# A change to a kernel

A Trainium2 kernel in raw Bass. Each change is traced through the code before it is run; then its result is given, and at the end why.

## The inputs

From the reference program:

~~~python
D_MODEL = 1024
BATCH = 1
SEQ = 512
DEPTH = 1
N_HEADS = 8
HEAD_DIM = 64
V_DIM = 2 * HEAD_DIM
ROPE_THETA = 10000.0
Q_BLOCK = 128
SSM_GROUP = 16
SSM_GROUPS = 32
SSM_WIDTH = SSM_GROUP * SSM_GROUPS
SSM_STATE = 64
DT_MIN = 0.001
DT_MAX = 0.1
D_FF = 2816
CONV_WIDTH = 3
EPS = 1e-6
QK_COLS = N_HEADS * 2 * HEAD_DIM
V_COLS = N_HEADS * V_DIM
GATE_COLS = 2 * D_MODEL
IN_COLS = 2 * QK_COLS + V_COLS + SSM_WIDTH + GATE_COLS
N_ATTN_HEADS = 8
ATTN_WIDTH = N_ATTN_HEADS * HEAD_DIM
DILATED_PATTERNS = ((128, 1), (512, 4), (2048, 16))
SPAN = 128
MAX_DILATION = 16
PAD_MULT = MAX_DILATION * SPAN
LRU_WIDTH = D_MODEL // 2
N_LRU_BLOCKS = 8
LRU_BLOCK = LRU_WIDTH // N_LRU_BLOCKS
CONV_WIDTH_2 = 4
LRU_C = 8.0
MIX_WIDTH = ATTN_WIDTH + LRU_WIDTH
IN_WIDTH = 3 * ATTN_WIDTH + 2 * LRU_WIDTH
D_FF_2 = 4 * D_MODEL
NORM_EPS = 1e-6
_drawn_inputs = setup_inputs
def setup_inputs(seed=0):
    out = dict(first_inputs(seed))
    for name, value in second_inputs(seed + 1).items():
        if name != "x":
            out[name + "_2"] = value
    return out
def setup_inputs(seed=0):
    import zlib
    import numpy as np
    out = dict(_drawn_inputs(seed))
    spreads = {}
    factors = {'q_norm_gain': 4.401,
     'k_norm_gain': 5.575,
     'lambda_q1': 64.0,
     'subln_gain': 3.762,
     'ssm_a_re': 64.0,
     'ssm_a_im': 32.296,
     'ssm_log_dt': 34.336,
     'ssm_b_re': 45.744,
     'ssm_b_im': 46.008,
     'ssm_c_re': 45.88,
     'ssm_c_im': 45.752,
     'b_glu': 49.986,
     'norm2_gain': 3.644,
     'conv_b': 3.052,
     'b_rgate_2': 64.0,
     'b_igate_2': 64.0,
     'mix_norm_pre_2': 7.285,
     'mix_norm_post_2': 8.0,
     'mlp_norm_pre_2': 8.0,
     'mlp_norm_post_2': 8.0,
     'conv_b_2': 8.0}
    for name, (base, spread) in spreads.items():
        noise = np.random.default_rng([zlib.crc32(name.encode()), seed]).standard_normal(out[name].shape)
        drawn = base * np.exp(spread * noise) if base else spread * noise
        out[name] = __import__('jax').numpy.asarray(drawn.astype(out[name].dtype))
    for name, factor in factors.items():
        out[name] = (out[name] * factor).astype(out[name].dtype)
    return out
~~~

## The kernel

This version passes the check below. Parts that the changes do not touch are left out, as marked.

~~~python
from contextlib import ExitStack
import concourse.bass as bass
from concourse import mybir
P = 128
T = 512
D = 1024
KT = D // P
HEADS = 8
QB = T // P
FF1 = 2816 // P
FF2 = 4096 // P
SSM_T = 512 // P
LANE_T = 2048 // P
# ... lines 14 to 16 left out
STEP = 8
NCH = T // STEP
GRP = 16
# ... lines 20 to 30 left out
SMALL = 221312
# ... lines 32 to 84 left out
for _n in UNITS:
# ... lines 86 to 92 left out
    TILES_AFTER.append(_o)
# ... lines 94 to 109 left out
def aux_order():
# ... lines 111 to 113 left out
    for h in range(HEADS + 2):
        g = h - 1
        if 0 <= g < HEADS:
            x.append(("vt", g))
            s += [("s", g, 0), ("s", g, 1)]
        if h >= 2:
            y.append(("pv", h - 2))
        if 0 <= g < HEADS:
            s += [("t", g, 0), ("t", g, 1)]
        if h < HEADS:
            x.append(("ssq_k", h))
        if h >= 2:
            y.append(("ssq_o", h - 2))
        if 0 <= g < HEADS:
            s += [("s", g, 2), ("s", g, 3)]
        if h < HEADS:
            x.append(("ssq_q", h))
# ... lines 131 to 133 left out
    for t in range(LRU_T):
        x.append(("rg", t))
        y.append(("ig", t))
    for j in range(PAIRS + 1):
        if j > 0:
            for i in (0, 2):
                s += [("p", j - 1, i), ("p", j - 1, i + 1), ("t2", j - 1, i), ("t2", j - 1, i + 1)]
            y.append(("pv2", j - 1))
        if j < PAIRS:
            x.append(("vt2", j))
# ... lines 144 to 148 left out
def build(nc, weights, x_dram, consts, rope, masks, params, ssm_b, ssm_c, lru_w, out):
    with ExitStack() as ctx:
        def sb(name, shape, dt=F32, scope=ctx):
            return scope.enter_context(nc.sbuf_tensor(name, shape, dt))
        def sem(name):
            return ctx.enter_context(nc.semaphore(name))
# ... lines 155 to 159 left out
        hid = sb("hid", [P, KT, T])
        with ExitStack() as s:
# ... lines 162 to 165 left out
        def small():
            at = SMALL
            for name, shape, dt, size in (("cst", [P, C_ROT], F32, 4 * C_ROT), ("msk", [P, N_MASK], BF16, 2 * N_MASK),
# ... lines 169 to 171 left out
                yield nc.alloc_sbuf_tensor_at(name, shape, dt, offset=at)
                at += -(-size // 32) * 32
        cst, msk, prm, lam_t, lcf, soft, blocks, gain_swapped, both = small()
        with ExitStack() as first:
            gates = sb("gates", [P, 16, T], scope=first)
            with ExitStack() as s:
                mix_lo_high = sb("mix_lo_high", [P, 4, T], F32R, scope=s)
            with ExitStack() as s:
                sq_lo = sb("sq_lo", [P, 3, T], F32R, scope=s)
            y5 = sb("y5", [P, SSM_T, T], scope=first)
            with ExitStack() as s:
                gt = sb("gt", [P, 2, LANE_T, STEP + 1, GRP], scope=s)
                toep = sb("toep", [P, 2 * LANE_T, P], scope=s)
                e_sb = sb("e_sb", [P, 2, LANE_T, P], scope=s)
                lane = sb("lane", [P, 24, LANE_T], scope=s)
                pw = sb("pw", [P, 2, STEP + 1, LANE_T], scope=s)
                m16 = sb("m16", [P, GRP], scope=s)
                skip = sb("skip", [P, SSM_T, GRP], scope=s)
            with ExitStack() as s:
                rtab = sb("rtab", [P, 2, T], scope=s)
                kq_raw = sb("kq_raw", [P, 2, T], scope=s)
                kq_rs = sb("kq_rs", [P, 3, T], scope=s)
                rope_a = sb("rope_a", [P, T], scope=s)
                kq_rot = sb("kq_rot", [P, 2, T], scope=s)
                kk = sb("kk", [P, 2, T], scope=s)
                qq = sb("qq", [P, 2, T], scope=s)
                v_raw = sb("v_raw", [P, T], scope=s)
                with ExitStack() as s2:
                    g_hi = sb("g_hi", [P, SSM_T, T], F32R, scope=s2)
                    g_lo = sb("g_lo", [P, SSM_T, T], F32R, scope=s2)
                    s_hi = sb("s_hi", [P, SSM_T, T], F32R, scope=s2)
                    s_lo = g_lo
                vv = sb("vv", [P, 2, QB, P], scope=s)
                pr = sb("pr", [P, 2, 2, T], scope=s)
                pa = sb("pa", [P, 2, T], scope=s)
                pt = sb("pt", [P, QB, T], scope=s)
            o_split = sb("o_split", [P, 15, T], F32R, scope=first)
            mix_hi = sb("mix_hi", [P, KT, T], F32R, scope=first)
            mix_lo_low = sb("mix_lo_low", [P, 4, T], F32R, scope=first)
        with ExitStack() as s:
            act_hi = sb("act_hi", [P, 2, CHUNK, T], F32R, scope=s)
            act_lo = sb("act_lo", [P, 2, CHUNK, T], F32R, scope=s)
            cnv = sb("cnv", [P, 2, 2, T], scope=s)
            hsrc = sb("hsrc", [P, 2, T], scope=s)
            cu = sb("cu", [P, 2, T], scope=s)
        acc = sb("acc", [P, KT, T])
        with ExitStack() as s:
            mx2_hi = sb("mx2_hi", [P, KT, T], F32R, scope=s)
            mx2_lo = sb("mx2_lo", [P, KT, T], F32R, scope=s)
            xc = sb("xc", [P, LRU_T, T], scope=s)
            tt = sb("tt", [P, LRU_T, T], scope=s)
            lru_b = sb("lru_b", [P, 2, LRU_T, P], scope=s)
            kk2 = sb("kk2", [P, 2, T], scope=s)
            qq2 = sb("qq2", [P, 2, T], scope=s)
            v_raw2 = sb("v_raw2", [P, T], scope=s)
            vv2 = sb("vv2", [P, QB, P], scope=s)
            prob2 = sb("prob2", [P, 6, T], scope=s)
            soft2 = sb("soft2", [P, 2, 8], scope=s)
        ra, ii = acc[:, 0:4], acc[:, 4:8]
        pr2 = prob2[:, 0:4].rearrange("p (n c) t -> p n c t", c=2)
        pt2 = [a.rearrange("p c (b q) -> p c b q", q=P) for a in (prob2[:, 4:6], acc[:, 4:6])]
        with ExitStack() as s:
            act2_hi = sb("act2_hi", [P, 2, CHUNK, T], F32R, scope=s)
            act2_lo = sb("act2_lo", [P, 2, CHUNK, T], F32R, scope=s)
            rel = sb("rel", [P, T], scope=s)
            rstd_sq = sb("rstd_sq", [P, T], scope=s)
            nrm_t = sb("nrm_t", [P, T], scope=s)
        sq_sum = {n: rstd_sq if n == 5 else rstd for n in range(1, 7)}
        a5_hi, a5_lo = act2_lo[:, 1], act2_lo[:, 0]
        b_in = gates[:, 4:6, :].rearrange("p a t -> p (a t)").rearrange("p (s r m) -> p s r m", r=2, m=P)
        c_in = gates[:, 6:8, :]
        u_rows = pairs[:].rearrange("p a t -> p (a t)").rearrange("p (g c) -> p g c", c=NCH)
        mag_t = gates[:, 6:8, :].rearrange("p a t -> p (a t)").rearrange("p (n c) -> p n c", c=NCH)
        b_lane = hid[:, 4:6, :]
        c_eff = hid[:, 6, :].rearrange("p (r n c) -> p r n c", r=2, c=GRP)
        b_eff = hid[:, 7, :].rearrange("p (r n c) -> p r n c", r=2, c=GRP)
        turn_t = y5[:].rearrange("p a t -> p (a t)").rearrange("p (r n c) -> p r n c", r=2, c=NCH)
        e_lane = toep[:].rearrange("p (r n) m -> p r n m", r=2)
        gt_flat = gt[:].rearrange("p r n d c -> p (r n d c)")
        toep_flat = toep[:].rearrange("p g m -> p (g m)")
        e_flat = e_sb[:].rearrange("p r n m -> p (r n m)")
# ... lines 253 to 259 stand in the diff
        ones_first = gates[:, 2, 0:P]
        sq_first = gates[:, 8:16, :]
        sq_hi = [pairs_r[:, 2], pairs_r[:, 3], pairs_r[:, 0]]
        sq_full = nrm[:, 1]
        u_dram = nc.dram_tensor("u_dram", (2 * LANE_T, GRP, STEP, NCH), F32).ap()
        k_dram = nc.dram_tensor("k_dram", (2 * LANE_T, GRP, P), F32).ap()
        o_last = pairs_r[:, 2]
        o_slots = [0, 1, 2, 3, 4, 5, 7, 8, 9, 14, 10, 11, 12, 13, 6, None]
        def o_half(h, low):
            slot = o_slots[2 * h + low]
            return o_last if slot is None else o_split[:, slot]
        def mix_lo(m):
            return mix_lo_low[:, m] if m < 4 else mix_lo_high[:, m - 4]
        def mix(m):
            return gates[:, 8 + m]
        def psum(name, shape):
            return ctx.enter_context(nc.psum_tensor(name, shape, F32))
        pg = [psum(f"pg{b}", [P, T]) for b in range(2)]
        px, py = psum("px", [P, T]), psum("py", [P, T])
        ps = [psum(f"ps{b}", [P, 2, T]) for b in range(2)]
        w_landed = [sem(f"w_landed{s}") for s in range(RING)]
        hi_done = sem("hi_done")
        lo_in = [sem(f"lo_in{s}") for s in range(RING)]
        tile_done = sem("tile_done")
        pg_free = [sem(f"pg_free{b}") for b in range(2)]
        px_full, px_free = sem("px_full"), sem("px_free")
        py_full, py_free = sem("py_full"), sem("py_free")
        ps_full, ps_free = sem("ps_full"), [sem(f"ps_free{b}") for b in range(2)]
        src_done, xhi_done, xlo_done = sem("src_done"), sem("xhi_done"), sem("xlo_done")
        x_landed = [sem(f"x_landed{n}") for n in range(4)]
        m_landed = sem("m_landed")
        c_landed, p_landed, s_landed, r_landed, l_landed, x2_landed = (
            sem(n) for n in ("c_landed", "p_landed", "s_landed", "r_landed", "l_landed", "x2_landed"))
        stored = sem("stored")
        sum_high, sum_low = sem("sum_high"), sem("sum_low")
# ... lines 295 to 302 stand in the diff
        sums_low, blocks_made = [sem("k_low"), sem("q_low"), sem("o_low")], sem("blocks_made")
        gelu_done, gate_done = sem("gelu_done"), sem("gate_done")
        act_c, dve_c = sem("act_c"), sem("dve_c")
        roped, maxed, combed, o_sq, o_done = (sem(n) for n in ("roped", "maxed", "combed", "o_sq", "o_done"))
        rs_k, rs_q, rs_o = sem("rs_k"), sem("rs_q"), sem("rs_o")
        cnv_act, silu_done, res_done = sem("cnv_act"), sem("silu_done"), sem("res_done")
        fin_mul, fin_pe, fin_act, fin_pool, fin_done = (sem(n) for n in ("fin_mul", "fin_pe", "fin_act", "fin_pool", "fin_done"))
        half_sum, half_ln = sem("half_sum"), sem("half_ln")
        xc_act, xc_done, la_done, tt_dve, tt_act, lru_h = (sem(n) for n in ("xc_act", "xc_done", "la_done", "tt_dve", "tt_act", "lru_h"))
        pv2_hi, cnv_done, gelu2_done, acc_done = sem("pv2_hi"), sem("cnv_done"), sem("gelu2_done"), sem("acc_done")
        ident = cst[:, C_ID:C_ID + P]
        ones = cst[:, C_ONES:C_ONES + P]
        block_ones = cst[:, C_BLK:C_BLK + P]
        mult = cst[:, C_MULT:C_MULT + T]
        ident_b = msk[:, M_ID:M_ID + P]
        def par(name, i=0):
            a, w = PARAMS[name]
            return prm[:, a + i:a + i + 1]
        def pars(name):
            a, w = PARAMS[name]
            return prm[:, a:a + w]
        def cc(i):
            return cst[:, i:i + 1]
        def lows(u):
# ... lines 327 to 338 left out
        halves = [slice(0, HALF), slice(HALF, T)]
# ... lines 340 to 345 left out
        def _(sp):
            for n in range(4):
                sp.dma_start(hid[:, 2 * n:2 * n + 2], x_dram[:, 2 * n:2 * n + 2]).then_inc(x_landed[n], 16)
# ... lines 349 to 368 left out
            for t in range(SSM_T):
                evacuated(sp, ("u", t))
                sp.dma_start(u_dram.rearrange("g i s c -> (g i) (s c)")[P * t:P * t + P], hid[:, t]).then_inc(u_out, 16)
# ... lines 372 to 374 left out
            for r in range(STEP):
                sp.dma_start(u_rows[GRP * r:GRP * r + GRP], u_dram[:, :, STEP - 1 - r, :].rearrange("g i c -> i g c"))\
# ... lines 377 to 379 left out
            sp.wait_ge(kt_made, 1)
            sp.dma_start(k_dram.rearrange("(s j) i m -> (j i) s m", j=STEP), kt).then_inc(k_out, 16)
            sp.wait_ge(toep_zero, 1)
            sp.wait_ge(k_out, 16)
            for r in range(STEP):
                sp.dma_start(toep[GRP * r:GRP * r + GRP, :, GRP * (STEP - 1 - r):P],
                             k_dram[:, :, 0:GRP * (r + 1)].rearrange("g i m -> i g m")).then_inc(k_in, 16)
# ... lines 387 to 412 left out
            for half, cols in enumerate(halves):
                for k in FIN_ORDER:
# ... lines 415 to 420 left out
                    sp.dma_start(out[:, k, cols], hid[:, k, cols]).then_inc(stored, 16)
            sp.wait_ge(stored, 16 * 2 * KT)
        @block.gpsimd
        def _(pool):
# ... lines 425 to 431 left out
            pool.memset(toep[:], 0.0).then_inc(toep_zero, 1)
            for v in range(11, len(UNITS)):
                lo(v, v % RING)
            for half, cols in enumerate(halves):
                for k in range(ON_PE, ON_PE + ON_POOL):
                    pool.wait_ge(fin_mul, KT * half + FIN_ORDER.index(k) + 1)
                    pool.tensor_tensor(hid[:, k, cols], hid[:, k, cols], acc[:, k, cols], ALU.add).then_inc(fin_pool, 1)
        @block.tensor
        def _(pe):
# ... lines 441 to 533 left out
            def into_turns(half):
                for r in range(2):
                    bank = flat(s_use((("er", half), r)))
                    pe.wait_ge(e_made, r + 1)
                    for n in range(LANE_T // 2):
                        last = pe.transpose(bank[:, P * n:P * n + P], e_lane[:, r, LANE_T // 2 * half + n, :], ident)
                    last.then_inc(ps_full, 1)
            def chunk_inputs():
                ps_read(pe, (("er", 1), 0))
                ps_read(pe, (("er", 1), 1))
                pe.wait_ge(u_in, 16 * STEP)
                for r in range(2):
                    bank = flat(s_use(("e", r)))
                    for n in range(LANE_T):
                        for h in range(2):
                            last = pe.matmul(bank[64 * h:64 * h + 64, NCH * n:NCH * n + NCH],
                                             e_sb[:, r, n, 64 * h:64 * h + 64], u_rows[:, 2 * n + h, :], start=True, stop=True)
                    last.then_inc(ps_full, 1)
            def kernels():
                x_use("kt")
                pe.wait_ge(g_made, 1)
                for t in range(SSM_T):
                    for r in range(2):
                        for q in range(4):
                            n = 4 * t + q
                            last = pe.matmul(px[32 * q:32 * q + 32, P * t:P * t + P], b_lane[:, r, 32 * n:32 * n + 32],
                                             gt[:, r, n, 0:STEP, :].rearrange("p d c -> p (d c)"), start=r == 0, stop=r == 1)
                last.then_inc(px_full, 1)
# ... lines 562 to 580 stand in the diff
                ps_read(pe, ("y", half))
                for step in range(STEP):
                    last = pe.transpose(flat(bank)[:, P * step:P * step + P], y_tok[half][:, step, :], ident)
                last.then_inc(ps_full, 1)
            behind = {2: [lambda: into_turns(0)], 3: [lambda: into_turns(1)], 4: [kernels], 5: [chunk_inputs],
                      10: [lambda: chunk_outputs(0), lambda: chunk_outputs(1)],
                      11: [lambda: output_turns(0), lambda: output_turns(1)]}
            first_pair()
            input_turns()
            for t in range(2, SSM_T):
                named(("u", t), XH, XL)
            for n, g in enumerate(GATES_FIRST):
                named(("gate", g), XH, XL)
                for step in behind.get(n, ()):
                    step()
            def scores(h, i):
                bank, w = s_use(("s", h, i)), P * (i + 1)
                pe.wait_ge(roped, 2 * h + 2)
                for c in range(2):
                    r = slice(64 * c, 64 * c + 64)
                    pe.matmul(bank[:, c, 0:w], qq[r, h % 2, P * i:P * i + P], kk[r, h % 2, 0:w], start=True, stop=False)
                for c in range(2):
                    last = pe.matmul(bank[:, c, P * i:w], ident_b, msk[:, M_TRI:M_TRI + P], start=False, stop=True)
                last.then_inc(ps_full, 1)
# ... lines 605 to 723 left out
            def last_sum(half, part):
                cols = halves[half]
                if part == 0:
# ... lines 727 to 731 left out
                    pe.matmul(sum_bank[half][:, cols], ones, sq_sum[6][:, cols], start=True, stop=False)
                else:
                    pe.wait_ge(sq_done, KT * 5 + KT + half)
                    pe.matmul(sum_bank[half][:, cols], ones, sqr[:, (KT - 1) % 2, cols], start=False, stop=True)                        .then_inc(half_sum, 1)
            def last_unit(name):
# ... lines 737 to 739 left out
                for half, cols in enumerate(halves):
                    bank = last_bank[half]
                    for k in range(KT):
# ... lines 743 to 745 left out
                        xh, xl = act2_hi[:, 1, k, cols], act2_lo[:, 1, k, cols]
                        pe.matmul(bank[:, cols], wh, xh, start=k == 0, stop=False)
                        pe.matmul(bank[:, cols], wh, xl, start=False, stop=False)
                        last = pe.matmul(bank[:, cols], wl, xh, start=False, stop=k == KT - 1)
# ... lines 750 to 782 left out
            def scores2(j, i):
                bank, w = s_use(("p", j, i)), P * (i + 1)
                for c in range(2):
                    r = slice(64 * c, 64 * c + 64)
# ... lines 787 to 797 left out
            def values2(j, i):
# ... lines 799 to 801 left out
                for b in range(i + 1):
                    for c in range(2):
                        r = slice(64 * c, 64 * c + 64)
# ... lines 805 to 861 left out
            def residual(k, half):
# ... lines 863 to 868 left out
                pe.matmul(fin_banks[half][k][:, halves[half]], ident, hid[:, k, halves[half]], start=True, stop=False)
# ... lines 870 to 886 left out
        def _(act):
            sent = {}
            def put(ins, s):
                ins.then_inc(s, 1)
                sent[s.name] = sent.get(s.name, 0) + 1
                return sent[s.name]
            def hi(u):
# ... lines 894 to 899 left out
                act.activation(w_hi[:, s], w_raw[:, s], ACT.Copy)
                put(act.activation(w_lo[:, s], w_raw[:, s], ACT.Copy, scale=-1.0), hi_done)
# ... lines 902 to 912 left out
            def split_hi(group, k, dst, src):
                act.wait_ge(src_done, SRC[group] + k + 1)
                put(act.activation(dst, src, ACT.Copy), xhi_done)
# ... lines 916 to 921 left out
            def high_of_sum(n):
                act.wait_ge(sq_read, adds_until(n + 1))
                put(act.activation(pairs_r[:, 2], sq_sum[n][:], ACT.Copy), sum_high)
# ... lines 925 to 934 left out
            for k in range(KT):
                act.wait_ge(x_landed[k // 2], 16)
                put(act.activation(sq_first[:, k], hid[:, k], ACT.Square), sq_done)
# ... lines 938 to 940 left out
            put(act.activation(w_hi[:, 0], w_raw[:, 0], ACT.Copy), hi_done)
# ... lines 942 to 944 left out
            put(act.activation(w_hi[:, 1], w_raw[:, 1], ACT.Copy), hi_second)
# ... lines 946 to 948 left out
            for k in range(KT):
                split_hi("norm1", k, x_hi[:, k], nrm[:, k % 2])
                if k in (0, 2, 4):
                    u = k // 2 + 1
                    put(act.activation(w_lo[:, u], w_raw[:, u], ACT.Copy, scale=-1.0), hi_done)
                if k in (1, 3):
                    u = k // 2 + 2
                    act.wait_ge(w_landed[u], 16)
                    act.activation(w_hi[:, u], w_raw[:, u], ACT.Copy)
# ... lines 958 to 965 left out
            for t in range(SSM_T):
                if t > 0:
                    ahead(("u", t))
                a = done(("u", t))
                free(act.activation(hid[:, t].rearrange("p (s c) -> p s c", c=NCH), a.rearrange("p (c s) -> p s c", s=STEP),
                                    ACT.Copy), ("u", t))
                if t == 1:
                    for r in range(2):
                        act.activation(b_lane[:, r], ps_ready(act, ("bt", r))[:, 0, :], ACT.Copy)\
                            .then_inc(ps_free[SUSE[("bt", r)] % 2], 1)
            act.activation(blocks[:, 0], ones, ACT.Copy)
            act.activation(blocks[:, 1], block_ones, ACT.Copy).then_inc(blocks_made, 1)
            def gate(g):
                ahead(("gate", g))
                free(act.activation(gates[:, g], done(("gate", g)), ACT.Sigmoid), ("gate", g))
            for n, g in enumerate(GATES_FIRST):
                gate(g)
                if n in (2, 3):
                    for r in range(2):
                        use = (("er", n - 2), r)
                        act.activation(e_sb[:, r, LANE_T // 2 * (n - 2):LANE_T // 2 * (n - 1), :].rearrange("p n m -> p (n m)"),
                                       ps_ready(act, use)[:].rearrange("p a t -> p (a t)"), ACT.Copy)\
                            .then_inc(ps_free[SUSE[use] % 2], 1)
# ... lines 989 to 994 stand in the diff
                        bank = ps_ready(act, use)
                        for h in range(2):
                            ins = act.activation(y_tok[half].rearrange("p s (w h c) -> p h w s c", h=2, c=GRP)[:, h],
                                                 bank[:, h, :].rearrange("p (w s c) -> p w s c", s=STEP, c=GRP), ACT.Copy)
                        ins.then_inc(ps_free[SUSE[use] % 2], 1)
                if n == 11:
                    for half in range(2):
                        use = ("yt", half)
                        bank = ps_ready(act, use)
                        for t in range(2):
                            ins = act.activation(y5[:, 2 * half + t].rearrange("p (c s) -> p s c", s=STEP),
                                                 bank[:].rearrange("p a t -> p (a t)").rearrange("p (s a c) -> p a s c", s=STEP, c=NCH)[:, t],
                                                 ACT.Gelu_apprx_tanh)
                        ins.then_inc(ps_free[SUSE[use] % 2], 1)
            ps_read(act, ("yt", 0))
            ps_read(act, ("yt", 1))
            for t in range(SSM_T):
                put(act.activation(g_hi[:, t], y5[:, t], ACT.Copy), xhi_done)
            act.dma_start(rtab[:], rope).then_inc(r_landed, 16)
            def exps(use, dst, w, i, negmax, sums):
                act.wait_ge(maxed, EXPS[use] + 1)
                bank = ps_ready(act, use)
                for c in range(2):
# ... lines 1018 to 1024 left out
            def turned(h, i):
                w = P * (i + 1)
                bank = ps_ready(act, ("t", h, i))
                act.activation(pt[:, 0:i + 1, P * i:w], bank[:, 0, 0:w].rearrange("p (j q) -> p j q", q=P), ACT.Copy)\
                    .then_inc(ps_free[SUSE[("t", h, i)] % 2], 1)
            def kq_out(h, name, n, gain):
# ... lines 1031 to 1034 left out
                free(act.activation(kq_raw[:, n], a, ACT.Copy), (name, h))
# ... lines 1036 to 1045 left out
            def glu(m):
# ... lines 1047 to 1049 left out
                free(act.activation(hid[:, m], a, ACT.Sigmoid, bias=par("b_glu", m)), ("glu", m))
            def late_gate(g):
                free(act.activation(gates[:, g], done(("gate", g)), ACT.Copy), ("gate", g))
# ... lines 1053 to 1055 left out
            free(act.activation(v_raw[:], done(("v", 0)), ACT.Copy), ("v", 0))
# ... lines 1057 to 1068 left out
            def o_high(h):
# ... lines 1070 to 1072 left out
                put(act.activation(o_half(h, 0), hid[:, h], ACT.Copy), xhi_done)
            for h in range(1, HEADS + 2):
# ... lines 1075 to 1079 left out
                if attends:
                    px_ready(("vt", g))
                    act.activation(vv[:, g % 2], px[:].rearrange("p (j d) -> p j d", d=P), ACT.Copy).then_inc(px_free, 1)
# ... lines 1083 to 1093 left out
                if h >= 2:
                    py_ready(("pv", h - 2))
                    put(act.activation(sq_hi[2] if h <= HEADS else nrm[:, 0], py[:], ACT.Square), o_sq)
                    act.activation(hid[:, h - 2], py[:], ACT.Copy).then_inc(py_free, 1)
# ... lines 1098 to 1116 left out
                if h < HEADS:
                    ahead(("v", h))
                    free(act.activation(v_raw[:], done(("v", h)), ACT.Copy), ("v", h))
# ... lines 1120 to 1126 left out
            for g in GATES_LAST:
                evacuated(act, ("gate", g))
                act.activation(gates[:, g], gates[:, g], ACT.Sigmoid).then_inc(gate_done, 1)
            for m in range(KT):
                ahead(("attn", m))
                if m >= 2:
                    if m == 2:
                        act.wait_ge(xlo_done, SPLIT["o"] + KT)
                    act.dma_start(hid[:, m - 2], x_dram[:, m - 2]).then_inc(x2_landed, 16)
                split_hi("mix", m, mix_hi[:, m], mix(m))
                if m >= KT - 2:
                    act.dma_start(hid[:, m], x_dram[:, m]).then_inc(x2_landed, 16)
            ln_and_exp()
            for m in range(KT):
                ahead(("out", m))
                evacuated(act, ("out", m))
                square(2, m, hid[:, m])
# ... lines 1144 to 1148 left out
            for kind, c in order:
# ... lines 1150 to 1169 left out
                else:
                    if (kind, c) == order[-1]:
                        ln_and_exp()
                    for m in range(KT):
                        ahead(("down", c, m))
                        if (kind, c) == order[-1]:
                            evacuated(act, ("down", c, m))
                            square(3, m, hid[:, m])
# ... lines 1178 to 1194 left out
            def turned2(j, i):
                w = P * (i + 1)
                bank = ps_ready(act, ("t2", j, i))
                act.activation(pt2[i % 2][:, :, 0:i + 1, :], bank[:, :, 0:w].rearrange("p c (b q) -> p c b q", q=P), ACT.Copy)\
# ... lines 1199 to 1204 left out
            def values2(j):
                px_ready(("vt2", j))
                act.activation(vv2[:], px[:].rearrange("p (b d) -> p b d", d=P), ACT.Copy).then_inc(px_free, 1)
            for j in range(PAIRS + 1):
# ... lines 1209 to 1241 left out
                if g >= 0:
                    py_ready(("pv2", g))
                    put(act.activation(mx2_hi[:, g], py[:], ACT.Copy), pv2_hi)
# ... lines 1245 to 1249 left out
            for m in range(KT):
                ahead(("out2", m))
                put(act.activation(x_hi[:, m], hid[:, m], ACT.Copy, scale=par("mlp_pre", m)), xhi_done)
                a = done(("out2", m))
                square(4, m, a)
                put(act.activation(a5_hi[:, m], a, ACT.Copy, scale=both[:, m:m + 1]), xhi_done)
                free(act.activation(acc[:, m], a, ACT.Copy), ("out2", m))
# ... lines 1257 to 1259 left out
            for k in range(KT):
                act.wait_ge(res_done, k + 1)
                put(act.activation(x_hi[:, k], hid[:, k], ACT.Copy, scale=par("mlp_pre", k)), xhi_done)
            order = ffn_order(FF2)
            for kind, c in order:
                a, b = chunks_of(FF2)[c]
                if kind == "up":
                    if c >= 2:
                        act.wait_ge(tile_done, TILE[("down2", c - 2, KT - 1)] + 1)
                    for i in range(a, b):
# ... lines 1270 to 1276 left out
                        if 0 <= i - 2 < KT:
                            square(5, i - 2, hid[:, i - 2])
# ... lines 1279 to 1282 left out
                else:
                    if (kind, c) == order[-1]:
                        ln_and_exp()
                    for m in range(KT):
                        ahead(("down2", c, m))
                        if c == 0:
                            free(act.activation(acc[:, m], done(("down2", c, m)), ACT.Copy), ("down2", c, m))
# ... lines 1290 to 1292 left out
            for half, cols in enumerate(halves):
                act.wait_ge(acc_done, half + 1)
                act.wait_ge(sq_read, adds_until(6) + KT - 3)
                put(act.activation(sqr[:, (KT - 1) % 2, cols], acc[:, KT - 1, cols], ACT.Square), sq_done)
                act.wait_ge(half_sum, half + 1)
                act.activation(rstd[:, cols], sum_bank[half][:, cols], ACT.Ln, bias=cc(C_EPS), scale=1.0 / D).then_inc(half_ln, 1)
                act.wait_ge(half_ln, half + 1)
                put(act.activation(sum_bank[half][:, cols], rstd[:, cols], ACT.Exp, scale=-0.5), rstd_ready)
            for half, cols in enumerate(halves):
                for k in range(ON_PE):
                    act.wait_ge(fin_pe, ON_PE * half + k + 1)
                    act.activation(hid[:, k, cols], fin_banks[half][k][:, cols], ACT.Copy).then_inc(fin_act, 1)
        @block.vector
        def _(dve):
            sent = {}
            def put(ins, s):
                ins.then_inc(s, 1)
                sent[s.name] = sent.get(s.name, 0) + 1
                dve.wait_ge(s, sent[s.name])
# ... lines 1312 to 1319 left out
            def tt_(out_, a, b, op=ALU.mult):
                return dve.tensor_tensor(out_, a, b, op)
# ... lines 1322 to 1325 left out
            def split_lo(n, dst, src, hi_):
                dve.wait_ge(xhi_done, n + 1)
                put(tt_(dst, src, hi_.bitcast(F32), ALU.subtract), xlo_done)
# ... lines 1329 to 1334 left out
            def low_of_sum(n):
                dve.wait_ge(sum_high, SPLIT_SUMS.index(n) + 1)
                put(tt_(pairs_r[:, 3], sq_sum[n][:], pairs_r[:, 2].bitcast(F32), ALU.subtract), sum_low)
            def scaled(group, m, gain, n, last=KT - 1):
                put(ts(nrm[:, m % 2], hid[:, m], par(gain, m), ALU.mult), src_done)
                for k in ([m - 1] if m > 0 else []) + ([m] if m == last else []):
                    if k == last:
                        low_of_sum(n)
                    split_lo(SPLIT[group] + k, x_lo[:, k], nrm[:, k % 2], x_hi[:, k])
# ... lines 1344 to 1361 left out
            link(ts(L(L_N), L(L_N), BIG, ALU.subtract))
# ... lines 1363 to 1367 left out
            dve.tensor_tensor(w_lo[:, 0], w_raw[:, 0], w_hi[:, 0].bitcast(F32), ALU.subtract).then_inc(lo_first, 1)
            root_ready(1)
            for k in range(KT + 1):
                if k < KT:
                    put(stt(nrm[:, k % 2], hid[:, k], par("norm1", k), rstd[:]), src_done)
# ... lines 1373 to 1401 left out
            link(tt_(L(L_T1), L(L_T1), L(L_T2), ALU.subtract))
# ... lines 1403 to 1408 left out
            def square_of(c, n, qc, qn):
# ... lines 1410 to 1412 left out
                tt_(L(qc), L(qc), L(L_T3), ALU.subtract)
# ... lines 1414 to 1419 left out
            for n in (1, 2, 4):
                def top(i):
                    return pw[:, i, n:n + 1, :].broadcast_to([P, n, LANE_T])
                low_re, low_im = pw[:, 0, 1:n + 1], pw[:, 1, 1:n + 1]
                t0 = gt_flat[:, 0:n * LANE_T].rearrange("p (d n) -> p d n", n=LANE_T)
                t1 = gt_flat[:, P:P + n * LANE_T].rearrange("p (d n) -> p d n", n=LANE_T)
# ... lines 1426 to 1429 left out
                tt_(pw[:, 0, n + 1:2 * n + 1], pw[:, 0, n + 1:2 * n + 1], t0, ALU.subtract)
                link(tt_(pw[:, 1, n + 1:2 * n + 1], pw[:, 1, n + 1:2 * n + 1], t1, ALU.add))
            def powers(i, d):
                return pw[:, i, 0:d].rearrange("p d (n o) -> p n d o", o=1).broadcast_to([P, LANE_T, d, GRP])
            def spread(a, d):
                return a.rearrange("p n (o c) -> p n o c", o=1).broadcast_to([P, LANE_T, d, GRP])
            def narrow(wide):
                return wide.rearrange("p r (n h c) -> p r n h c", h=2, c=GRP)
# ... lines 1438 to 1443 left out
            e_re, e_im = (e_lane[:, r].rearrange("p n (d c) -> p n d c", c=GRP) for r in range(2))
            e_t = gt_flat[:, 0:LANE_T * P].rearrange("p (n d c) -> p n d c", n=LANE_T, c=GRP)
            put(times(e_re, e_t, powers(0, STEP), spread(b_eff[:, 0], STEP), powers(1, STEP), spread(b_eff[:, 1], STEP),
                      ALU.subtract), e_made)
            put(times(e_im, e_t, powers(0, STEP), spread(b_eff[:, 1], STEP), powers(1, STEP), spread(b_eff[:, 0], STEP),
                      ALU.add), e_made)
            c_wide = narrow(c_in)
            c_raw = gt_flat[:, 0:T].rearrange("p (r n c) -> p r n c", r=2, c=GRP)
            c_t = gt_flat[:, T:2 * T].rearrange("p (r n c) -> p r n c", r=2, c=GRP)
            def scalar(i):
                return lane[:, i, :].rearrange("p (n o) -> p n o", o=1).broadcast_to([P, LANE_T, GRP])
# ... lines 1455 to 1461 left out
            tt_(c_eff[:, 0], c_eff[:, 0], c_t[:, 0], ALU.subtract)
            link(stt(c_eff[:, 1], c_eff[:, 1], -1.0, c_t[:, 1], ALU.mult, ALU.subtract))
            for half in range(2):
                lanes_of = slice(LANE_T // 2 * half, LANE_T // 2 * (half + 1))
                g_re, g_im = gt[:, 0, lanes_of], gt[:, 1, lanes_of]
                g_t = y5[:].rearrange("p a t -> p (a t)")[:, 0:LANE_T // 2 * (STEP + 1) * GRP]\
                    .rearrange("p (n d c) -> p n d c", d=STEP + 1, c=GRP)
                w_re, w_im = (powers(r, STEP + 1)[:, lanes_of] for r in range(2))
                c_re, c_im = (spread(c_eff[:, r], STEP + 1)[:, lanes_of] for r in range(2))
                link(times(g_re, g_t, w_re, c_re, w_im, c_im, ALU.add))
                last = times(g_im, g_t, w_re, c_im, w_im, c_re, ALU.subtract)
                if half == 0:
                    link(last)
                else:
                    put(last, g_made)
# ... lines 1477 to 1483 left out
            for k in range(6):
                n = 1 << k
                def at_n(i):
                    return lane[:, i, :].rearrange("p (t o) -> p t o", o=1).broadcast_to([P, LANE_T, n])
                old_c, old_s = turn_t[:, 0, :, 0:n], turn_t[:, 1, :, 0:n]
                new_c, new_s = turn_t[:, 0, :, n:2 * n], turn_t[:, 1, :, n:2 * n]
                t0 = gates[:, 4, 0:LANE_T * n].rearrange("p (t n) -> p t n", n=n)
                t1 = gates[:, 5, 0:LANE_T * n].rearrange("p (t n) -> p t n", n=n)
# ... lines 1492 to 1495 left out
                tt_(new_c, new_c, t0, ALU.subtract)
# ... lines 1497 to 1500 left out
                if k == 3:
                    link(dve.tensor_reduce(m16[:], ident.rearrange("p (j c) -> p c j", c=GRP), AX.X, ALU.add))
                    link(tt_(skip[:], m16[:].rearrange("p (o c) -> p o c", o=1).broadcast_to([P, SSM_T, GRP]),
                             pars("ssm_d").rearrange("p (s o) -> p s o", o=1).broadcast_to([P, SSM_T, GRP])))
                    px_read(dve, "kt")
                    put(tt_(kt[:, :, 0:GRP], kt[:, :, 0:GRP], skip[:], ALU.add), kt_made)
            link(tt_(L(L_M8), L(L_MAG), L(L_MAG)))
            link(tt_(L(L_M8), L(L_M8), L(L_M8)))
            link(tt_(L(L_M8), L(L_M8), L(L_M8)))
            link(dve.tensor_copy(mag_t, lane[:, L_M8, :].rearrange("p (n o) -> p n o", o=1).broadcast_to([P, LANE_T, NCH])))
            link(dve.memset(mag_t[:, :, 0:1], 0.0))
            def lanes(bank):
                return bank[:].rearrange("p a t -> p (a t)").rearrange("p (n c) -> p n c", c=NCH)
            co, si = turn_t[:, 0], turn_t[:, 1]
            ps_ready(dve, ("e", 1))
            in_re, in_im = (lanes(ps_ready(dve, ("e", r))) for r in range(2))
            tt_(vz[:, 0], in_re, co)
            tt_(v_m[:, 1], in_re, si).then_inc(ps_free[0], 1)
            tt_(vz[:, 1], in_im, co)
            tt_(v_m[:, 0], in_im, si).then_inc(ps_free[1], 1)
            ps_read(dve, ("e", 0))
            ps_read(dve, ("e", 1))
            tt_(vz[:, 0], vz[:, 0], v_m[:, 0], ALU.add)
            link(tt_(vz[:, 1], vz[:, 1], v_m[:, 1], ALU.subtract))
            for r in range(2):
                flow = vz[:, r].rearrange("p n c -> p (n c)")
                last = dve.tensor_tensor_scan(flow, mag_t.rearrange("p n c -> p (n c)"), flow, 0.0, ALU.mult, ALU.add)
            put(last, scanned)
            tt_(v_m[:, 0], vz[:, 0], co)
            link(tt_(v_m[:, 1], vz[:, 1], co))
            tt_(vz[:, 0], vz[:, 0], si)
# ... lines 1532 to 1539 stand in the diff
            link(ts(lam_t[:, 6:7], par("subln"), 1.0 - LAM_INIT, ALU.mult))
            dve.wait_ge(lane_act, 4)
            link(ts(lcf[:, 2], lcf[:, 1], 2.0, ALU.add))
            link(dve.reciprocal(lcf[:, 2], lcf[:, 2]))
            link(tt_(lcf[:, 2], lcf[:, 2], lcf[:, 1]))
            link(tt_(lcf[:, 3], lcf[:, 2], lcf[:, 2]))
            link(ts(lcf[:, 4], lcf[:, 3], 1.0 / 17, ALU.mult))
            for n in (15, 13, 11, 9, 7, 5, 3):
                link(stt(lcf[:, 4], lcf[:, 4], 1.0 / n, lcf[:, 3], ALU.add, ALU.mult))
            link(stt(lcf[:, 4], lcf[:, 4], 1.0, lcf[:, 2], ALU.add, ALU.mult))
            link(ts(lcf[:, 5], pars("lru"), -1.0, ALU.mult, 0.0, ALU.max))
            link(stt(lcf[:, 5], lcf[:, 4], 2.0, lcf[:, 5], ALU.mult, ALU.add))
            link(ts(lcf[:, 6], lcf[:, 5], 8.0, ALU.mult))
            link(ts(lcf[:, 7], lcf[:, 5], -8.0, ALU.mult))
            for t in range(SSM_T):
                split_lo(SPLIT["g"] + t, g_lo[:, t], y5[:, t], g_hi[:, t])
            for m in range(SSM_T):
                evacuated(dve, ("glu", m))
                put(tt_(y5[:, m], y5[:, m], hid[:, m]), src_done)
            for m in range(SSM_T):
                split_lo(SPLIT["s"] + m, s_lo[:, m], y5[:, m], s_hi[:, m])
            def maximum(use, w, i, s):
                bank = ps_ready(dve, use)
                put(dve.tensor_reduce(s[:, i % 2, 0:2], bank[:, :, 0:w], AX.X, ALU.max, negate=True), maxed)
# ... lines 1564 to 1579 left out
            def o_low(h):
                split_lo(SPLIT["o"] + h, o_half(h, 1), hid[:, h], o_half(h, 0))
            def sums_rest(h, n, src):
                link(tt_(sq_full, src, src))
                put(tt_(sq_lo[:, n], sq_full, sq_hi[n].bitcast(F32), ALU.subtract), sums_low[n])
# ... lines 1585 to 1587 left out
            def o_rest(h):
                py_read(dve, ("pv", h))
                sums_rest(h, 2, hid[:, h])
# ... lines 1591 to 1598 left out
            def ssm_out(n):
                for m in (2 * n, 2 * n + 1):
                    free(tt_(mix(m), done(("ssm", m)), gates[:, 8 + m]), ("ssm", m))
# ... lines 1602 to 1612 left out
            for h in range(1, HEADS + 2):
# ... lines 1614 to 1637 left out
                if h >= 2:
                    py_read(dve, ("pv", h - 2))
                    dve.wait_ge(rs_o, h - 1)
                    put(stt(hid[:, h - 2], hid[:, h - 2], lam_t[:, 6:7], kq_rs[:, 2]), o_done)
# ... lines 1642 to 1655 left out
            for m in range(KT + 1):
                if m < KT:
                    if m in GATES_LAST:
                        dve.wait_ge(gate_done, m - GATES_LAST[0] + 1)
                    free(tt_(nrm[:, m % 2], done(("attn", m)), gates[:, m]), ("attn", m))
# ... lines 1661 to 1665 left out
            for m in range(KT):
                free(tt_(hid[:, m], hid[:, m], done(("out", m)), ALU.add), ("out", m))
# ... lines 1668 to 1681 left out
            for kind, c in order:
# ... lines 1683 to 1699 left out
                else:
                    for m in range(KT):
                        if c > 0:
                            evacuated(dve, ("down", c - 1, m))
                        free(tt_(hid[:, m], hid[:, m], done(("down", c, m)), ALU.add), ("down", c, m))
# ... lines 1705 to 1754 left out
            for j in range(1, PAIRS + 1):
# ... lines 1756 to 1789 left out
                if g >= 0:
                    dve.wait_ge(pv2_hi, g + 1)
                    tt_(mx2_lo[:, g], py[:], mx2_hi[:, g].bitcast(F32), ALU.subtract).then_inc(py_free, 1)
                    py_read(dve, ("pv2", g))
            def gained_lo(n, dst, src, gain, hi_):
                dve.wait_ge(xhi_done, n + 1)
                put(stt(dst, src, gain, hi_.bitcast(F32), ALU.mult, ALU.subtract), xlo_done)
            for m in range(KT):
                gained_lo(SPLIT["early"] + 2 * m, x_lo[:, m], hid[:, m], par("mlp_pre", m), x_hi[:, m])
# ... lines 1799 to 1806 left out
            def norm4_lo(k):
                gained_lo(SPLIT["norm4"] + k, x_lo[:, k], hid[:, k], par("mlp_pre", k), x_hi[:, k])
            for m in range(KT):
                link(stt(nrm_t[:], acc[:, m], par("mix_post", m), rstd[:]))
                put(tt_(hid[:, m], hid[:, m], nrm_t[:], ALU.add), res_done)
# ... lines 1812 to 1850 left out
            def last_tile(half):
                name, cols = ("down2", 3, KT - 1), halves[half]
                dve.wait_ge(tile_done, TILE[name] + 1 + half)
                put(tt_(acc[:, KT - 1, cols], acc[:, KT - 1, cols], last_bank[half][:, cols], ALU.add), acc_done)
            last_tile(0)
            for half, cols in enumerate(halves):
                root_ready(6 + half)
                for n, k in enumerate(FIN_ORDER):
                    put(stt(acc[:, k, cols], acc[:, k, cols], par("mlp_post", k), sum_bank[half][:, cols]), fin_mul)
                    if (half, n) == (0, 0):
                        last_tile(1)
                put(tt_(hid[:, KT - 1, cols], hid[:, KT - 1, cols], acc[:, KT - 1, cols], ALU.add), fin_done)
# ... lines 1863 to 1911 left out
def _parameters(i):
    import numpy as np
    def cols(a):
        return np.asarray(a).reshape(-1, P).T
    def lanes(a):
        return np.asarray(a).reshape(LANE_T, P).T
# ... lines 1918 to 1920 left out
    parts = {
        "norm1": cols(i["norm1_gain"][0]), "norm2": cols(i["norm2_gain"][0]),
        "mix_pre": cols(i["mix_norm_pre_2"][0]), "mix_post": cols(i["mix_norm_post_2"][0]),
        "mlp_pre": cols(i["mlp_norm_pre_2"][0]), "mlp_post": cols(i["mlp_norm_post_2"][0]),
        "qg": cols(np.tile(i["q_norm_gain"][0], 2)), "kg": cols(np.tile(i["k_norm_gain"][0], 2)),
        "subln": cols(i["subln_gain"][0]), "lam": lam,
        "cw": np.concatenate([cols(i["conv_w"][0][j]) for j in range(3)], axis=1), "cb": cols(i["conv_b"][0]),
        "b_glu": cols(i["b_glu"][0]), "ssm_d": cols(i["ssm_d"][0]),
        "a_re": lanes(i["ssm_a_re"][0]), "a_im": lanes(i["ssm_a_im"][0]),
        "log_dt": lanes(np.repeat(i["ssm_log_dt"][0], 64)),
        "cw2": np.concatenate([cols(i["conv_w_2"][0][j]) for j in range(4)], axis=1), "cb2": cols(i["conv_b_2"][0]),
        "b_r": cols(i["b_rgate_2"][0]), "b_i": cols(i["b_igate_2"][0]), "lru": cols(i["lru_lambda_2"][0]),
# ... lines 1933 to 1937 left out
    c = np.zeros((P, 2, LANE_T, 32), np.float32)
# ... lines 1939 to 1948 left out
    return out, b, c.reshape(P, 2, LANE_T * 32), lru
def kernel(**inputs):
# ... lines 1951 to 1961 left out
    args = [nc.dram_tensor(n, a.shape, mybir.dt.from_np(a.dtype), kind="ExternalInput").ap() for n, a in arrays.items()]
    args.append(nc.dram_tensor("out", (P, KT, T), F32, kind="ExternalOutput").ap())
# ... lines 1964 to 1966 left out
~~~

## The check

Each version is built for the chip and then run in the instruction-level simulator with its race detector on. The run must end, and the outputs must be finite and agree with the reference within bounds. A version can fail by a data race, a semaphore race, a deadlock, NaN or inf, wrong values, a read of memory that it has not written, or a refusal by the build. The simulator fills memory that was never written with NaN and refuses most reads of bytes that still belong to an earlier tile.

## Change 1, to the kernel above

~~~diff
--- before.py
+++ after.py
@@ -253,7 +253,9 @@
         vz = e_flat[:, 0:2 * LANE_T * NCH].rearrange("p (r n c) -> p r n c", r=2, c=NCH)
         v_m = e_flat[:, 2 * LANE_T * NCH:4 * LANE_T * NCH].rearrange("p (r n c) -> p r n c", r=2, c=NCH)
         y_tok = [a.rearrange("p (s m) -> p s m", s=STEP) for a in
-                 (hid[:, 4:6, :].rearrange("p a t -> p (a t)"), hid[:, 6:8, :].rearrange("p a t -> p (a t)"))]
+                 (gates[:, 4:6, :].rearrange("p a t -> p (a t)"), gates[:, 6:8, :].rearrange("p a t -> p (a t)"))]
+        second_g = hid[:, 4:8, :].rearrange("p a t -> p (a t)").rearrange("p (n m) -> p n m", m=P)
+        stacked_g = [lambda m: gt[:, 0, m, 1:STEP + 1, :].rearrange("p d c -> p (d c)"), lambda m: second_g[:, m, :]]
         states_t = turn_t
         kt = rstd[:].rearrange("p (s m) -> p s m", m=P)
         msk_raw = gates[:, 0:2, :].rearrange("p a t -> p (a t)")[:, 0:N_MASK]
@@ -295,8 +297,8 @@
         sq_done, sq_read, rstd_ready = sem("sq_done"), sem("sq_read"), sem("rstd_ready")
         both_made, h5_read = sem("both_made"), sem("h5_read")
         lane_act, lane_dve, lam_dve = sem("lane_act"), sem("lane_dve"), sem("lam_dve")
-        e_made, g_made, scanned, states, toep_zero, kt_made = (
-            sem(n) for n in ("e_made", "g_made", "scanned", "states", "toep_zero", "kt_made"))
+        e_made, g_made, scanned, states, stacked, toep_zero, kt_made = (
+            sem(n) for n in ("e_made", "g_made", "scanned", "states", "stacked", "toep_zero", "kt_made"))
         u_out, u_in, k_out, k_in = (sem(n) for n in ("u_out", "u_in", "k_out", "k_in"))
         swapped = [sem("swapped_k"), sem("swapped_q")]
         ones_made, lo_first, hi_second = sem("ones_made"), sem("lo_first"), sem("hi_second")
@@ -562,19 +564,17 @@
             def chunk_outputs(half):
                 bank = flat(s_use(("y", half)))
                 pe.wait_ge(states, 1)
+                pe.wait_ge(stacked, 3)
                 pe.wait_ge(k_in, 16 * STEP)
                 for w in range(4):
                     group = []
                     for h, side in ((0, 0), (1, 1), (1, 0), (0, 1)):
                         m = 4 * (2 * half + side) + 2 * (w // 2) + w % 2
-                        group.append((slice(64 * side, 64 * side + 64), slice(64 * h, 64 * h + 64), m, 2 * m + h, T * h + P * w))
-                    for cols, rows, m, g, at in group:
+                        group.append((slice(64 * side, 64 * side + 64), h, m, 2 * m + h, T * h + P * w))
+                    for cols, h, m, g, at in group:
                         pe.matmul(bank[cols, at:at + P], u_rows[:, g, :], toep[:, g, :], start=True, stop=False)
-                    for r in range(2):
-                        for cols, rows, m, g, at in group:
-                            last = pe.matmul(bank[cols, at:at + P], states_t[rows, r, m, :],
-                                             gt[rows, r, m, 1:STEP + 1, :].rearrange("p d c -> p (d c)"),
-                                             start=False, stop=r == 1)
+                    for cols, h, m, g, at in group:
+                        last = pe.matmul(bank[cols, at:at + P], states_t[:, h, m, :], stacked_g[h](m), start=False, stop=True)
                 last.then_inc(ps_full, 1)
             def output_turns(half):
                 bank = s_use(("yt", half))
@@ -989,6 +989,14 @@
                 if n == 4:
                     px_ready("kt")
                     act.activation(rstd[:], px[:], ACT.Copy).then_inc(px_free, 1)
+                if n in (5, 6):
+                    r = n - 5
+                    act.wait_ge(g_made, 1)
+                    act.activation(second_g[64 * r:64 * r + 64].rearrange("p n (d c) -> p n d c", c=GRP),
+                                   gt[64:P, r, :, 1:STEP + 1, :], ACT.Copy).then_inc(stacked, 1)
+                if n == 7:
+                    act.wait_ge(stacked, 1)
+                    act.activation(gt[64:P, 0, :, 1:STEP + 1, :], gt[0:64, 1, :, 1:STEP + 1, :], ACT.Copy).then_inc(stacked, 1)
                 if n == 10:
                     for half in range(2):
                         use = ("y", half)
@@ -1532,8 +1540,11 @@
             link(tt_(vz[:, 1], vz[:, 1], si))
             dve.memset(states_t[:, 0, :, 0:1], 0.0)
             link(dve.memset(states_t[:, 1, :, 0:1], 0.0))
-            tt_(states_t[:, 0, :, 1:NCH], v_m[:, 0, :, 0:NCH - 1], vz[:, 1, :, 0:NCH - 1], ALU.subtract)
-            put(tt_(states_t[:, 1, :, 1:NCH], v_m[:, 1, :, 0:NCH - 1], vz[:, 0, :, 0:NCH - 1], ALU.add), states)
+            for h in range(2):
+                lane_rows = slice(64 * h, 64 * h + 64)
+                tt_(states_t[0:64, h, :, 1:NCH], v_m[lane_rows, 0, :, 0:NCH - 1], vz[lane_rows, 1, :, 0:NCH - 1], ALU.subtract)
+                last = tt_(states_t[64:P, h, :, 1:NCH], v_m[lane_rows, 1, :, 0:NCH - 1], vz[lane_rows, 0, :, 0:NCH - 1], ALU.add)
+            put(last, states)
             px_read(dve, "lam")
             link(tt_(lam_t[:, 4:5], lam_t[:, 3:4], lam_t[:, 2:3], ALU.subtract))
             link(ts(lam_t[:, 5:6], lam_t[:, 4:5], -LAM_INIT, ALU.add))
~~~

### Trace

1. The hunks in order.
 - Views: `y_tok` moves from `hid[:, 4:8]` to `gates[:, 4:8]`. `second_g` is a new view of `hid[:, 4:8]` as [128, 16, 128], and `stacked_g` picks the moving operand for h = 0 or 1.
 - Semaphores: `stacked` is added.
 - PE `chunk_outputs`: waits `stacked` 3, and the two K=64 state matmuls per group member become one K=128 matmul. Banks are those of `s_use(("y", half))`.
 - ACT: copies at n = 5, 6, 7 touch `gt` and `second_g`.
 - DVE: `states_t` gets a new layout, index 1 being h and partition half being re/im, through four tensor ops.

2. Algebra. The old product for (m, h) was states[rows, 0]·gt[rows, 0] + states[rows, 1]·gt[rows, 1], with rows = 64h..64h+63. The DVE now writes `states_t[0:64, h]` = v_m[rows, 0] − vz[rows, 1] (the old r=0 value), and `states_t[64:P, h]` = v_m[rows, 1] + vz[rows, 0] (the old r=1 value).
 For h=0 the operand is `gt[:, 0, m, 1:9]`: partitions 0..63 hold gt[0:64, 0], and 64..127 hold gt[0:64, 1] after the n=7 copy.
 For h=1, `second_g[0:64]` = gt[64:P, 0] from n=5 and `second_g[64:128]` = gt[64:P, 1] from n=6. Both contractions equal the old sums. Column 0 is zeroed by the two memsets, which cover all partitions and both indices.

3. Shapes. `second_g` has 4·512 = 2048 = 16·128 elements. The slice `[64r:64r+64]` viewed with c=16 is [64, 16, 8, 16], and the source `gt[64:P, r, :, 1:9, :]` is [64, 16, 8, 16]. The n=7 pair has the same shape. `states_t[:, h, m, :]` is [128, 64] against an operand of [128, 128], so the output is 64 rows by 128 columns, which is `bank[cols, at:at+P]`. For half=1, w=3, side=1: m = 12 + 2 + 1 = 15, in range, and g goes up to 31.

4. Can the n=5 write into `hid[:, 4:8]` overtake a reader? `b_lane` (slots 4, 5) is read by `kernels()`, whose last matmul signals `px_full`. ACT passes `px_ready("kt")` at n=4, before n=5, and the matmuls complete in program order. `c_eff` (slot 6) and `b_eff` (slot 7) are read by the DVE ops that end in `put(last, g_made)`; ACT waits `g_made` 1, and VectorE is strict FIFO. The u DMAs read slots 0..3 only. Norm1's use of `hid` precedes all of this through the u tiles. Lines 1477 to 1483 are left out; the printed turn-table code after them works in `turn_t` and `gates`.

5. Does the n=7 write into `gt[64:P, 0, :, 1:9]` destroy something still needed? Its readers are `kernels()`, finished as in step 4, and the n=5 copy with r=0. ACT waits `stacked` 1 before n=7, and the first increment is that of n=5. The n=6 increment is issued later on the same FIFO engine, so it cannot stand in for the first one. The n=6 copy reads `gt[64:P, 1]`, disjoint from n=7's write and only read elsewhere. The source `gt[0:64, 1]` dates from before `g_made`. No later printed DVE line uses `gt_flat` as scratch.

6. PE side of `stacked`. The increments are one at n=5, one at n=6 and one at n=7, so 3 in all. `pe.wait_ge(stacked, 3)` needs all of them. The call sits in `behind[10]`, while ACT needs PE's work only up to the gate at n=7 to deliver them; that work precedes position 10 in PE order. `g_made` was already needed by `kernels` at position 4. The graph has no cycle. The second call, half 1, finds 3 still there.

7. `second_g` remains live during `chunk_outputs(1)` while ACT evacuates half 0. In the old placement `y_tok[0]` would have hit it; the new one writes `gates[:, 4:6]`. So who owns `gates[:, 4:8]` then? `b_in`, `c_in`, the `t0`/`t1` scratch and `mag_t` live there. The last reader is the scan on `mag_t`, before `scanned` and `states`. ACT's write follows `ps_ready(act, ("y", half))`, PE signalled that after waiting `states`, and so the chain is closed.
 Might a sigmoid gate occupy those slots? The definition of `GATES_FIRST` is left out, but its loop tests up to n = 11, and `mag_t` in 6:8 and the scratch in 4:5 coexist with the loop. `GATES_LAST` is a contiguous run below 8, which fits 4..7 and leaves twelve for the first list. Late gates are written after ACT's ("yt") evacuations, and these follow PE's reads of `y_tok`. That order holds.

8. PSUM flags. In a group the four `start=True` matmuls go to (side 0, h 0), (side 1, h 1), (side 0, h 1), (side 1, h 0). `at` = 512h + 128w selects the bank and side selects quadrants 0-1 or 2-3, so each is a separate bank × quadrant set. The Trainium skill's PSUM page says `first_mm` clears the whole bank over the quadrants written. The clearing at w=1 happens after w=0's accumulations have been issued, and nothing adds to w=0 later. One accumulating matmul per region with `stop=True` completes it. Using K=128 puts the state matmuls on all rows, like the toep ones, so no differing row tiles write one bank.

9. DVE operands. For h=0 both inputs start at partition 0; for h=1 both at 64. The inputs therefore share a start quadrant and the two-input hang of the VectorE page has no such instruction. Only the outputs move between 0 and 64, with 64 partitions each. Inputs `vz`, `v_m` come after `link(tt_(vz[:, 1], ...))`, and the `turn_t` positions being overwritten were read as `co`/`si` before that link. Only the fourth op increments `states`; the first three are earlier on a FIFO engine and write disjoint regions. The four together cover both halves and both h, columns 1..63.

10. ACT operands: SBUF fp32 in and out, three free dims at most, start partitions 0 or 64, with r=0 moving from 64 to 0. `Copy` is used, already common in this kernel. SBUF does not grow, since all are views. One more semaphore name is added.

11. Later reuse. `y5` is overwritten by the Gelu at n=11 after ("yt"), which follows both `chunk_outputs` calls in PE order, so `states_t` is no longer read. `hid[:, 4:8]` is next written in the attention loop, after ACT waited ("yt"). The rtab DMA into memory aliasing `gt`'s scope is issued after the same waits.

12. Weighing: no fault was found. The riskiest new access is the in-place overwrite of `gt[64:P, 0]` at n=7, closed by `act.wait_ge(stacked, 1)` together with `px_ready("kt")` at n=4. Second is `y_tok` in `gates[:, 4:8]`, which rests partly on an unseen gate list. The forecast is that the version passes.

Verdict before the run: it passes the check (chance of passing: 88 in 100).

### Result

The version passed the check. It also gave the right result on a Trainium2 chip.

## Why change 1 passed

A near version failed with a data race:

~~~text
RaceCondition: Single-core race (core 0)
WRITE(gs) without proper synchronization with prior op READ(e_sb) which is PE instruction #319, but this WRITE is only synchronized with PE instructions through #318.
Prior Instruction I-1211 :  PE Matmult wait:S[ps_free0]>=3 out=[dt.float32@ps0_set:[[1024, 64], [1, 64]]] in=[dt.float32@pairs_set:[[2048, 128], [1, 64]], dt.float32@e_sb_set:[[4096, 128], [1, 64]]] start_tensor_calc=True stop_tensor_calc=True tile_size=(128, 64) tile_position=(0, 0) 
[cut]
~~~

From that version to this one (the hunks that bear on the fault; 2 others are left out):

~~~diff
--- before.py
+++ after.py
@@ -207,6 +207,4 @@
                 pt = sb("pt", [P, QB, T], scope=s)
             o_split = sb("o_split", [P, 15, T], F32R, scope=first)
-            with ExitStack() as s:
-                gs = sb("gs", [P, 2, LANE_T, P], scope=s)
             mix_hi = sb("mix_hi", [P, KT, T], F32R, scope=first)
             mix_lo_low = sb("mix_lo_low", [P, 4, T], F32R, scope=first)
@@ -256,5 +254,7 @@
         v_m = e_flat[:, 2 * LANE_T * NCH:4 * LANE_T * NCH].rearrange("p (r n c) -> p r n c", r=2, c=NCH)
         y_tok = [a.rearrange("p (s m) -> p s m", s=STEP) for a in
-                 (hid[:, 4:6, :].rearrange("p a t -> p (a t)"), hid[:, 6:8, :].rearrange("p a t -> p (a t)"))]
+                 (gates[:, 4:6, :].rearrange("p a t -> p (a t)"), gates[:, 6:8, :].rearrange("p a t -> p (a t)"))]
+        second_g = hid[:, 4:8, :].rearrange("p a t -> p (a t)").rearrange("p (n m) -> p n m", m=P)
+        stacked_g = [lambda m: gt[:, 0, m, 1:STEP + 1, :].rearrange("p d c -> p (d c)"), lambda m: second_g[:, m, :]]
         states_t = turn_t
         kt = rstd[:].rearrange("p (s m) -> p s m", m=P)
@@ -990,9 +990,12 @@
                     px_ready("kt")
                     act.activation(rstd[:], px[:], ACT.Copy).then_inc(px_free, 1)
-                if 5 <= n < 9:
-                    h, r = divmod(n - 5, 2)
+                if n in (5, 6):
+                    r = n - 5
                     act.wait_ge(g_made, 1)
-                    act.activation(gs[64 * r:64 * r + 64, h].rearrange("p n (d c) -> p n d c", c=GRP),
-                                   gt[64 * h:64 * h + 64, r, :, 1:STEP + 1, :], ACT.Copy).then_inc(stacked, 1)
+                    act.activation(second_g[64 * r:64 * r + 64].rearrange("p n (d c) -> p n d c", c=GRP),
+                                   gt[64:P, r, :, 1:STEP + 1, :], ACT.Copy).then_inc(stacked, 1)
+                if n == 7:
+                    act.wait_ge(stacked, 1)
+                    act.activation(gt[64:P, 0, :, 1:STEP + 1, :], gt[0:64, 1, :, 1:STEP + 1, :], ACT.Copy).then_inc(stacked, 1)
                 if n == 10:
                     for half in range(2):
~~~

The new ACT copies run at n = 5, 6 and 7, and PE issues `chunk_inputs` right after gate 5. A target that PE is still reading there would break.

The near version did this. It copied into `gs`, and the message pairs WRITE(gs) with a PE Matmult reading `pairs` and `e_sb`, #319. The operand shapes fit `chunk_inputs`. Its wait on `g_made` says nothing of that matmul. ACT's knowledge through #318 likely comes from gate 5's tile, and the write is likely the n = 5 copy. That the two buffers share bytes follows from the message.

This version drops `gs`. `second_g` is `hid[:, 4:8]`, and the n = 7 copy lands in `gt[64:P, 0]`. `chunk_inputs` reads only `e_sb` and `u_rows`. The PE readers of `hid` slots 4 and 5 and of `gt` before this point are the matmuls of `kernels`. ACT passes `px_ready("kt")` at n = 4, and the tensor engine page has matmuls complete in program order. DVE's use of `c_eff` and `b_eff` ends before `g_made`. `act.wait_ge(stacked, 1)` orders the overwrite after the n = 5 read. `pe.wait_ge(stacked, 3)` holds the consumer.

The rule, from the message, is that a write must be ordered behind the exact instruction that last reads those bytes.

The trace in hindsight. The forecast was right. Step 4 decided it: `px_ready("kt")` at n = 4 covers the matmuls of `kernels` and `g_made` covers the DVE readers. Step 5 closed the in-place copy into `gt`.

Step 7 guessed the contents of `GATES_FIRST` and `GATES_LAST`, which are not printed. Step 4 passed over left-out DVE lines. Steps 4, 7 and 11 rely on wait helpers whose bodies are left out. The simulator's pass settles for its run that `y_tok` in `gates[:, 4:8]` meets no unordered access; the correct chip run agrees on values. The trace never set the copies beside `chunk_inputs`, the concurrent reader that the near version hit.

To carry over. When a change copies operands into reused memory while another engine is still working, list the last reader of the target's bytes under every alias. Check that the copy's waits reach that instruction, not merely the producer of the copy's source.
